# A change to a kernel

A Trainium2 kernel in Tile. Each change is traced through the code before it is run; then its result is given, and at the end why.

## The inputs

From the reference program:

~~~python
D_MODEL = 1024
BATCH = 1
SEQ = 1024
DEPTH = 1
GRID_W = 64
CTX_LEN = 256
HEAD_DIM = 64
N_Q_HEADS = 8
N_KV_HEADS = 2
GROUP = N_Q_HEADS // N_KV_HEADS
WINDOW = 128
BLOCK = 128
ROPE_THETA = 10000.0
N_FOURIER_GROUPS = 4
FOURIER_GROUP_CH = 128
FOURIER_W = N_FOURIER_GROUPS * FOURIER_GROUP_CH
Q_W = N_Q_HEADS * HEAD_DIM
KV_W = N_KV_HEADS * HEAD_DIM
IN_W = Q_W + 2 * KV_W + FOURIER_W + 2 * D_MODEL
D_FF = 2816
CONV_WIDTH = 3
EPS = 1e-6
NEG = -1e30
kernel_name = "hybrid_swa_fnet_convffn_dit_block"
_drawn_inputs = setup_inputs
def setup_inputs(seed: int = 0) -> dict:
    key = jax.random.key(seed)
    ks = jax.random.split(key, 19)
    f32 = jnp.float32
    D = D_MODEL
    def nrm(k, shape, s):
        return jax.random.normal(k, shape, f32) * s
    return {
        'x': nrm(ks[0], (BATCH, SEQ, D), 1.0),
        'c': nrm(ks[1], (BATCH, D), 1.0),
        'ctx': nrm(ks[2], (BATCH, CTX_LEN, D), 1.0),
        'c_ctx': nrm(ks[3], (D,), 1.0),
        'w_mod': nrm(ks[4], (DEPTH, D, 6 * D), 0.5 * D ** -0.5),
        'b_mod': nrm(ks[5], (DEPTH, 6 * D), 0.01),
        'g_pre1': 1.0 + nrm(ks[6], (DEPTH, D), 0.05),
        'g_post1': 1.0 + nrm(ks[7], (DEPTH, D), 0.05),
        'g_pre2': 1.0 + nrm(ks[8], (DEPTH, D), 0.05),
        'g_post2': 1.0 + nrm(ks[9], (DEPTH, D), 0.05),
        'w_in': nrm(ks[10], (DEPTH, D, IN_W), D ** -0.5),
        'sink': nrm(ks[11], (DEPTH, N_Q_HEADS), 0.5),
        'w_pa': nrm(ks[12], (DEPTH, Q_W, D), Q_W ** -0.5),
        'w_pf': nrm(ks[13], (DEPTH, FOURIER_W, D), FOURIER_W ** -0.5),
        'w_out': nrm(ks[14], (DEPTH, D, D), D ** -0.5),
        'w_up': nrm(ks[15], (DEPTH, D, 2 * D_FF), D ** -0.5),
        'conv_w': nrm(ks[16], (DEPTH, CONV_WIDTH, D_FF), CONV_WIDTH ** -0.5),
        'conv_b': nrm(ks[17], (DEPTH, D_FF), 0.01),
        'w_down': nrm(ks[18], (DEPTH, D_FF, D), D_FF ** -0.5),
    }
def setup_inputs(seed=0):
    import zlib
    import numpy as np
    out = dict(_drawn_inputs(seed))
    spreads = {}
    factors = {'b_mod': 3.678,
     'g_pre1': 3.364,
     'g_post1': 3.702,
     'g_pre2': 2.998,
     'g_post2': 3.798,
     'sink': 64.0,
     'conv_b': 28.297}
    for name, (base, spread) in spreads.items():
        noise = np.random.default_rng([zlib.crc32(name.encode()), seed]).standard_normal(out[name].shape)
        drawn = base * np.exp(spread * noise) if base else spread * noise
        out[name] = __import__('jax').numpy.asarray(drawn.astype(out[name].dtype))
    for name, factor in factors.items():
        out[name] = (out[name] * factor).astype(out[name].dtype)
    return out
~~~

## The kernel

This version passes the check below. Parts that the changes do not touch are left out, as marked.

~~~python
import math
from contextlib import ExitStack
import numpy as np
import concourse.bass as bass
import concourse.tile as tile
from concourse import mybir
from concourse._compat import with_exitstack
F = mybir.dt.float32
R = mybir.dt.float32r
AF = mybir.ActivationFunctionType
ALU = mybir.AluOpType
AX = mybir.AxisListType
P = 128
D = 1024
S = 1024
L = 256
NT = S // P
KT = D // P
# ... lines 19 to 30 left out
def block_kernel(ctx: ExitStack, tc: tile.TileContext, t: dict, out: bass.AP, dbg: dict):
    nc = tc.nc
    PSUM = bass.MemoryType.PSUM
    def pool(name, bufs=1, side=None, space=None):
# ... lines 35 to 39 left out
        return tc.alloc_tile_pool(name=name, bufs=bufs, reuse_waits="tile", **kw) if space != bass.MemoryType.DRAM else tc.alloc_tile_pool(name=name, bufs=bufs, space=space)
# ... lines 41 to 45 left out
    def s(name, dtype=F):
        return spool.tile([P, 512], dtype, tag="s", name=name, bufs=40)
# ... lines 48 to 50 left out
    def tt(out, a, b, op, eng=None):
        return (eng or nc.vector).tensor_tensor(out=out, in0=a, in1=b, op=op)
    def add(out, a, b, eng=None):
        return tt(out, a, b, ALU.add, eng)
    def sub(out, a, b, eng=None):
        return tt(out, a, b, ALU.subtract, eng)
    def mul(out, a, b, eng=None):
        return tt(out, a, b, ALU.mult, eng)
    def split(hi, lo, src, lo_eng=None):
        copy(hi, src)
        sub(lo, src, fbits(hi), lo_eng)
    def mm3(ps, a, b, start, stop):
        (ah, al), (bh, bl) = a, b
        nc.tensor.matmul(ps, ah, bh, start=start, stop=False, skip_group_check=True)
        nc.tensor.matmul(ps, ah, bl, start=False, stop=False, skip_group_check=True)
        nc.tensor.matmul(ps, al, bh, start=False, stop=stop, skip_group_check=True)
# ... lines 67 to 72 left out
    ax = const.tile([P, 2, KT], F, name="ax")
    sx = const.tile([P, 2, KT], F, name="sx")
    a2 = const.tile([P, KT], F, name="a2")
    s2 = const.tile([P, KT], F, name="s2")
# ... lines 77 to 85 left out
    def tiny(name, n, bufs=4, dtype=F):
        return small.tile([P, n], dtype, tag=f"ty{n}", name=name, bufs=bufs)
    def rstd_of(parts, name, fill=None):
        v = tiny(f"v{name}", 1, 16)
        add(v, parts[:, 0:1], parts[:, 1:2])
        nc.vector.tensor_scalar(out=v, in0=v, scalar1=1.0 / D, scalar2=EPS, op0=ALU.mult, op1=ALU.add)
# ... lines 92 to 98 left out
        nc.vector.scalar_tensor_tensor(out=n1, in0=r, scalar=v, in1=r, op0=ALU.mult, op1=ALU.mult)
        nc.vector.tensor_scalar(out=n1, in0=n1, scalar1=-0.5, scalar2=1.5, op0=ALU.mult, op1=ALU.add)
# ... lines 101 to 103 left out
    def rstd_steps(parts, name):
        v, sq, r, n1, r2 = (tiny(f"{n}{name}", 1, 16) for n in ("v", "sq", "r", "n1", "r2"))
        def one():
            add(v, parts[:, 0:1], parts[:, 1:2])
            nc.vector.tensor_scalar(out=v, in0=v, scalar1=1.0 / D, scalar2=EPS, op0=ALU.mult, op1=ALU.add)
            nc.scalar.activation(out=sq, in_=v, func=AF.Sqrt)
        def two():
            nc.vector.reciprocal(out=r, in_=sq)
            nc.vector.scalar_tensor_tensor(out=n1, in0=r, scalar=v, in1=r, op0=ALU.mult, op1=ALU.mult)
            nc.vector.tensor_scalar(out=n1, in0=n1, scalar1=-0.5, scalar2=1.5, op0=ALU.mult, op1=ALU.add)
# ... lines 114 to 123 left out
    MOV = {"P1": "B11", "P2": "B21", "P3": "B22", "P4": "T4n", "P5": "T1", "P6": "T2", "P7": "T3"}
    OPS = ("B11", "B21", "T2", "T1", "T3", "T4n", "B22")
    def hb_tiles(hp, ops, n, ta="ha", tb="hb"):
        res = {}
        for o in ops:
            a = [hp.tile([P, 3, 512], R, tag=ta, name=f"{o}a{i}", bufs=n) for i in range(2)]
            b = [hp.tile([P, 1, 512], R, tag=tb, name=f"{o}b{i}", bufs=n) for i in range(2)]
            res[o] = list(zip(a, b))
        return res
    def hb_puts(hb, o, srcs, eng=None):
        for i, ks in ((0, slice(0, 3)), (1, slice(3, 4))):
            for c, src in srcs.items():
                split(*(x[i][:, :, c * P:(c + 1) * P] for x in hb[o]), src.rearrange("p (k n) -> p k n", k=4)[:, ks, :], eng)
    def hb_part(hb, o, cs, k0, k1, eng=None):
        for c, src in cs.items():
            for i, (a, b) in enumerate(((0, 3), (3, 4))):
                a, b = max(a, k0), min(b, k1)
                if a < b:
                    split(*(x[i][:, a - 3 * i:b - 3 * i, c * P:(c + 1) * P] for x in hb[o]),
                          src[:, a * P:b * P].rearrange("p (k n) -> p k n", n=P), eng)
    def moving(hb):
        return {o: [[a[:, 0, :], a[:, 1, :], a[:, 2, :], b[:, 0, :]] for a, b in hb[o]] for o in hb}
    START = [(j, p) for p in ("P1", "P2", "P5", "P6", "P7") for j in range(3)] + [(0, "P4"), (0, "P3")]
    STA = {"P1": "A11", "P2": "A12", "P3": "S4", "P4": "A22", "P5": "S1", "P6": "S2", "P7": "S3"}
    BANK = {"P1": "X", "P6": "X", "P7": "X", "P4": "X", "P5": "Y", "P3": "Y", "P2": "Z"}
    FIRST = {"P1", "P5", "P2"}
    def wino_items(n, start=()):
        items = list(start)
        for i in range(n + 1):
            for p in ("P1", "P2", "P4", "P3", "P6", "P5", "P7"):
                j = i - 1 if p in ("P4", "P3") else i
                if 0 <= j < n and (j, p) not in items:
                    items.append((j, p))
# ... lines 157 to 163 stand in the diff
            ld, _, nm, _, nk = pairs[j]
            parts = ld[p]
            w = nk * P
            if len(parts) == 1:
                st[j][STA[p]] = s(f"r{p}_{nm}")[:, :w]
                load(out=st[j][STA[p]], in_=parts[0])
                return
            if 2 * w <= 512:
                both = s(f"b{p}_{nm}", R)
                st[j][p] = both[:, :w], both[:, w:2 * w]
            else:
                st[j][p] = s(f"h{p}_{nm}", R)[:, :w], s(f"l{p}_{nm}", R)[:, :w]
            for x, src in zip(st[j][p], parts):
                load(out=fbits(x), in_=src)
        def do_load(j, keys=("A11", "A21", "A12", "A22")):
            ld, _, nm, _, nk = pairs[j]
            for k in keys:
                if k not in st[j]:
                    st[j][k] = s(f"{k}_{nm}")[:, :nk * P]
                    ld(k, st[j][k])
        def do_add(j, o):
            d, nm, w = st[j], pairs[j][2], pairs[j][4] * P
            if o in d:
# ... lines 187 to 202 stand in the diff
            nm, w = pairs[j][2], pairs[j][4] * P
            st[j][p] = (s(f"h{p}_{nm}", R)[:, :w], s(f"l{p}_{nm}", R)[:, :w])
            split(*st[j][p], st[j][STA[p]], eng)
            if not ready(j):
                rest(j)
        def rest(j):
            if "P1" in st[j] and "S3" in st[j]:
                do_add(j, "S2")
                if "P2" in st[j]:
                    do_add(j, "S4")
        def do_mm(j, p, ks=None):
            d, (_, _, nm, hb, nk) = st[j], pairs[j]
            b = BANK[p]
# ... lines 216 to 218 left out
            bh, bl = hb[MOV[p]]
            for k in ks or range(nk):
                mm3(d[b], (hi[:, k * P:(k + 1) * P], lo[:, k * P:(k + 1) * P]), (bh[k], bl[k]),
                    p in FIRST and k == 0, k == nk - 1)
        def do_evac(j, p):
            d, ev, nm = st[j], pairs[j][1], pairs[j][2]
            if p in ("P1", "P6", "P7"):
                d["s" + p] = s(f"sn{p}_{nm}")
                copy(d["s" + p], d["X"])
            q = {"P2": (11, "Z", "sP1"), "P3": (12, "Y", "sP6"), "P4": (21, "X", None), "P7": (22, "Y", "sP7")}.get(p)
            return ev(q[0], d[q[1]], d.get(q[2])) if q else None
        def do_hi(j, p):
            if p in st[j] or ("half", p) in st[j]:
                return
            nm, w = pairs[j][2], pairs[j][4] * P
            st[j]["half", p] = (s(f"h{p}_{nm}", R)[:, :w], s(f"l{p}_{nm}", R)[:, :w])
            copy(st[j]["half", p][0], st[j][STA[p]])
        def do_lo(j, p):
            if p in st[j]:
                return
            st[j][p] = hi, lo = st[j].pop(("half", p))
            sub(lo, st[j][STA[p]], fbits(hi))
            if not ready(j):
                rest(j)
        due = {}
        def at_item(k, *fns):
            due.setdefault(k, []).extend(fns)
        def flush(k):
            fns = due.pop(k, [])
# ... lines 248 to 253 left out
        def ahead(k):
            for i in range(k + 1, min(k + 12, m)):
                j, p = items[i]
                if ready(j):
                    if i <= k + (9 if len(pairs[j][0][p]) == 1 else 6) and (j, p) not in seen["l"]:
# ... lines 259 to 263 left out
            for i in range(k + 1, min(k + 6, m)):
                j = items[i][0]
                if not ready(j) and j not in seen["a"]:
                    seen["a"].add(j)
                    do_add(j, "S1")
                    do_add(j, "S3")
                    rest(j)
            for n, fn in ((4, do_lo), (5, do_hi)):
                for i in range(k + 1, min(k + n, m)):
                    if fn is do_lo and ("half", items[i][1]) not in st[items[i][0]] and items[i][1] not in st[items[i][0]]:
                        do_hi(*items[i])
                    fn(*items[i])
        def run2(k0, k1):
            for k in range(k0, k1):
                for h in hooks.get(k, ()):
                    h()
                ahead(k)
                flush(k)
                j, p = items[k]
                do_mm(j, p)
                d, ev, nm = st[j], pairs[j][1], pairs[j][2]
                if p in ("P1", "P6", "P7"):
                    d["s" + p] = s(f"sn{p}_{nm}")
                    copy(d["s" + p], d["X"])
                    if ready(j):
                        at_item(k + 1, lambda ev=ev, q={"P1": 11, "P6": 12, "P7": 22}[p], x=d["s" + p]: ev(q, None, x))
                q = {"P2": (11, "Z", "sP1"), "P3": (12, "Y", "sP6"), "P4": (21, "X", None), "P7": (22, "Y", "sP7")}.get(p)
# ... lines 291 to 294 left out
        m = len(items)
        def lead(k):
            for ahead, what in ((11, "l"), (5, "a"), (3, "c")):
                if 0 <= k + ahead < m:
                    j, p = items[k + ahead]
# ... lines 300 to 304 left out
                    elif j not in seen[what]:
# ... lines 306 to 308 left out
                        else:
                            do_add(j, "S1")
                            do_add(j, "S3")
                            rest(j)
        def main(k):
            do_mm(*items[k])
            with tc.high_priority(offset=300):
                post[k + 1] = do_evac(*items[k])
            after(k)
        def after(k):
# ... lines 319 to 324 left out
        def run(k0, k1):
            for k in range(k0, k1):
                for h in hooks.get(k, ()):
                    h()
                lead(k)
                if k >= 0:
                    main(k)
            if k1 == m:
                after(m)
        def mm(k, ks=None):
            do_mm(*items[k], ks)
        def evac(k, late=False):
            post[k + 1] = do_evac(*items[k])
            if not late:
                after(k)
        def evac2(k):
            do_evac(*items[k])
        if slots:
            return run2, ahead, flush, due, do_load, do_conv, do_add, mm, evac2, st
        return run, lead, main, do_load, do_conv, do_add, mm, evac, after, st
    psA = pool("psA", 1, space=PSUM)
    def ps(name):
        return psA.tile([P, 512], F, tag="ps", name=name, bufs=8)
    for r0 in range(0, VROWS, P):
# ... lines 349 to 351 left out
        pv = ps(f"pv{r0}")
# ... lines 353 to 355 left out
    nc.scalar.activation(out=small.tile([P, 1], F, name="warm"), in_=sv[:, 0:1], func=AF.Sqrt, scale=0.0)
    mul(sv, sv, vec[:, VC:VC + 16])
    hbp = pool("hb1", 1, side="right")
    hb = hb_tiles(hbp, ("B11", "T1"), 4, "ga", "gb")
    misc = pool("miscW", 1, side="left")
    sv32 = misc.tile([P, KT, 32], F, name="sv32")
# ... lines 362 to 368 left out
    def wm_load(k, c0):
        wm = misc.tile([P, 512], F, tag="wm", name=f"wm{c0}_{k}", bufs=6)
# ... lines 371 to 381 left out
    def wm_stage(q):
        for k in range(KT):
            i = q % 2 * 8 + k
            if i == 15:
                a = misc.tile([P, 512], F, tag="wm", name=f"wm{q}", bufs=6)
            else:
                if i % 3 == 0:
                    st_.append(hbp.tile([P, 3, 512], F, tag="ha", name=f"ws{q}{i}", bufs=10))
# ... lines 390 to 400 left out
    def x_norm(tk, fill=()):
# ... lines 402 to 440 left out
    def x_first(tk, ks=range(4), kh=0, eng=None):
# ... lines 442 to 523 left out
    mov = moving(hb)
    def w_in_pair(c1, c2, post, nm):
        return (w_quads(w_in, c1, c2), raw_evac(post, nm), nm, mov, 4)
    def g_pair(j):
        return w_in_pair(GA0 + j * P, GF0 + j * P, post_g(j), f"g{j}")
    pairs = []
    for j in range(6):
        pairs.append(g_pair(j))
        if j == 2:
            pairs.append(w_in_pair(K0, V0, post_kv, "kv"))
        if j in (2, 4):
            pairs.append(w_in_pair(Q0 + (j - 2) * P, Q0 + (j - 1) * P, post_q(j - 2), f"q{j - 2}"))
    pairs += [w_in_pair(F0 + j * P, F0 + (j + 1) * P, post_f(j), f"f{j}") for j in (0, 2)]
    pairs += [g_pair(j) for j in (6, 7)]
    items = wino_items(len(pairs), START)
    hooks = {}
    def at(k, *fns):
        hooks.setdefault(k, []).extend(fns)
    def gate_rows(i, h):
# ... lines 543 to 547 left out
        def done(rows):
            bt, gp = gtr[i, h]
            pg = ps(f"pg{i}{h}")
# ... lines 551 to 557 left out
    def col_vec(w, h):
        def done(rows):
            pc = ps(f"pc{w}{h}")
# ... lines 561 to 565 left out
            else:
                add(a2[:, ks], pc[:, :4], vec[:, VSC2 + h * 4:VSC2 + h * 4 + 4])
                nc.vector.scalar_tensor_tensor(out=a2[:, ks], in0=a2[:, ks], scalar=1.0, in1=vec[:, VG2 + h * 4:VG2 + h * 4 + 4],
                                               op0=ALU.add, op1=ALU.mult)
# ... lines 570 to 574 left out
    def ada_load(g, ks, spare=True):
        for k in ks:
            if k < 6 and spare:
                if k % 3 == 0:
                    st_.append(hbp.tile([P, 3, 512], F, tag="ha", name=f"wa{g}{k}", bufs=10))
# ... lines 580 to 583 left out
    def ada_rows(g, half):
        if half == 0:
            rowp[g] = ps(f"ar{g}")
# ... lines 587 to 601 left out
    for g in (6, 7):
        k0 = 28 + (g - 6) * 10
        for k in range(KT):
# ... lines 605 to 613 left out
    def ctx_norm(i):
        xt = cxt[i]
        ss = tiny(f"css{i}", 2, 8)
        for h in range(2):
            junk = s(f"jc{i}{h}")
            nc.scalar.activation(out=junk, in_=xt[h], func=AF.Square, accum_out=ss[:, h:h + 1])
# ... lines 620 to 622 left out
    def ctx_turn(i):
        for kh, pt in enumerate(transpose8(cxt[i], ps, f"c{i}")):
            for k in range(4):
# ... lines 626 to 630 left out
                if kh == 0:
                    nc.scalar.activation(out=o, in_=pt[:, k * P:(k + 1) * P], func=AF.Identity, scale=a, bias=b)
                else:
                    nc.vector.tensor_scalar(out=o, in0=pt[:, k * P:(k + 1) * P], scalar1=a, scalar2=b, op0=ALU.mult, op1=ALU.add)
    def ctx_split():
        for j in range(4):
            hc[j] = (s(f"hch{j}", R), s(f"hcl{j}", R))
# ... lines 638 to 642 left out
    def fold_group(g):
# ... lines 644 to 649 left out
        sub(tu[:, g:g + 1], pt_[:, o:o + 1], pt_[:, o + 1:o + 2])
        sub(tu2[:, g:g + 1], pt_[:, o + 2:o + 3], pt_[:, o + 3:o + 4])
# ... lines 652 to 654 left out
        sub(fo[:, 1:], f0[:, 1:], f1[:, :0:-1])
# ... lines 656 to 658 left out
        for w, src in enumerate((fe, fo)):
            d = s(f"fd{g}{w}")
            for e, op in enumerate((add, sub) if w == 0 else (sub, add)):
# ... lines 662 to 667 left out
    NI = len(items)
    where = {it: k for k, it in enumerate(items)}
    NP = len(pairs)
# ... lines 671 to 673 left out
    def ctx_kv():
        pkv = [ps(f"pkv{m}") for m in range(2)]
        for j in range(4):
            wh, wl = wkv[j]
            for k in range(2):
                for m in range(2):
                    o = k * 256 + m * P
                    mm3(pkv[m][:, :L], (wh[:, o:o + P], wl[:, o:o + P]), tuple(x[:, k * L:(k + 1) * L] for x in hc[j]),
                        j == 0 and k == 0, j == 3 and k == 1)
        kcs.append(s("kcs", R))
# ... lines 684 to 686 left out
    kx = where[NP - 5, "P1"] - 14
# ... lines 688 to 692 left out
    def late_loads(i):
# ... lines 694 to 703 left out
        elif i == 2:
            for j in range(4):
                wr = wkv[j]
                wkv[j] = (s(f"wkvh{j}", R), s(f"wkvl{j}", R))
                split(*wkv[j], wr)
        elif i == 3:
            for h in range(2):
                vT.append(s(f"vT{h}"))
                load(out=vT[h], in_=v_d[:, h * 512:(h + 1) * 512])
        else:
            for j in range(2):
                dtr[0, j] = s(f"dt0{j}")
# ... lines 716 to 722 stand in the diff
        wm_stage(0)
        wm_stage(1)
        for j in range(3):
            pre(j, ("A11",))
        wm_stage(2)
        wm_stage(3)
        x_load(4)
        x_load(5)
        pre(0, ("A12",))
        x_load(6)
        x_load(7)
        pre(1, ("A12",))
        pre(2, ("A12",))
        for j in range(3):
            pre(j, ("A21", "A22"))
        rope_load()
        hb.update(hb_tiles(hbp, [o for o in OPS if o not in hb], 10))
        mov.update(moving(hb))
        for tk in range(2):
            x_square(tk)
        x_norm(0)
        for tk in range(2, 4):
            x_square(tk)
        for tk in range(2):
# ... lines 747 to 752 left out
        for tk in range(2, 4):
# ... lines 754 to 769 left out
        hb_part(hb, "B11", {c: hraw[c, 0] for c in (0, 2, 1, 3)}, 0, 2)
        mod_rows(1, range(8))
        ada_load(0, range(KT))
        conv(0, "P1")
        mm(0, range(2))
        mod_copy(1)
        conv(1, "P1")
        mod_turn(1)
        mod_vec(1)
        for tk in range(4):
            x_first(tk, (2, 3), 0, alt_(tk))
        mm(1, range(2))
        conv(2, "P1")
        hb_part(hb, "B11", {c: hraw[c, 0] for c in (0, 2, 1, 3)}, 2, 4)
        mm(2, range(2))
        mod_rows(2, range(8))
        ada_load(1, range(KT))
# ... lines 787 to 798 left out
        ada_load(2, range(KT))
        hb_part(hb, "B21", b21, 0, 2)
        conv(0, "P2")
# ... lines 802 to 806 left out
        def turn(tk, kh):
            p_ = ps(f"ptx{tk}{kh}")
# ... lines 809 to 811 left out
        def t1(c, eng=None):
            sub(hraw[c, 0], hraw[c + 4, 0], hraw[c, 0], eng)
        for c in range(4):
            x_second(c, (2, 3), engs[c])
        hb_part(hb, "B21", b21, 2, 4)
        mm(3)
        x_norm(4)
        for tk in (4, 5):
            x_scale(tk, 0, nc.vector)
        conv(1, "P2")
        x_square(6)
        x_square(7)
        for tk in (4, 5):
            turn(tk, 0)
        conv(2, "P2")
        mm(4)
        x_norm(6)
        for tk in (6, 7):
            x_scale(tk, 0, nc.vector)
        for tk in (4, 5):
            x_first(tk, range(4), 0, alt_(tk))
        ada_rows(0, 0)
        for tk in (6, 7):
            turn(tk, 0)
        for tk in (6, 7):
# ... lines 837 to 839 left out
        for c in range(4):
            t1(c)
        sums(0, "S1")
        hb_puts(hb, "T1", {c: hraw[c, 0] for c in range(4)})
        conv(0, "P5")
        ada_copy(0)
        ada_load(3, range(KT))
        for tk in range(4, 8):
# ... lines 848 to 851 left out
        ada_load(4, range(KT))
        for tk in (4, 5):
            turn(tk, 1)
        for j in range(3):
            evac(j)
        for j in range(3, 6):
            evac(j, True)
        sums(1, "S1")
        conv(1, "P5")
        for tk in (4, 5):
            x_first(tk, range(4), 1)
        mm(6)
        for tk in (6, 7):
            turn(tk, 1)
        sums(2, "S1")
        conv(2, "P5")
        for tk in (6, 7):
# ... lines 869 to 871 left out
        for j in range(3):
            sums(j, "S3")
            sums(j, "S2")
        conv(0, "P6")
        mm(8)
        ada_rows(2, 1)
        for c in range(4):
            sub(hraw[c, 0], hraw[c + 4, 1], hraw[c, 0])
        hb_puts(hb, "T2", {c: hraw[c, 0] for c in range(4)})
        ada_copy(2)
        ada_load(5, range(KT))
        ada_rows(3, 0)
        ada_rows(3, 1)
        conv(1, "P6")
        conv(2, "P6")
# ... lines 887 to 889 left out
        for j in range(4, 9):
            after(j)
        evac(9)
        for c in range(4):
            sub(hraw[c + 4, 0], hraw[c + 4, 1], hraw[c + 4, 0])
        mm(10)
        ada_rows(4, 1)
        hb_puts(hb, "T3", {c: hraw[c + 4, 0] for c in range(4)})
        mm(11)
        ada_rows(5, 0)
        for j in range(3):
            conv(j, "P7")
        ada_copy(4)
        evac(10)
        evac(11)
        for c in range(4):
            sub(hraw[c, 0], hraw[c, 1], hraw[c, 0])
        for k in range(-12, 12):
            lead(k)
        mm(12)
        ada_rows(5, 1)
        hb_puts(hb, "T4n", {c: hraw[c, 0] for c in range(4)})
# ... lines 912 to 1052 left out
    class Unit:
# ... lines 1054 to 1091 left out
        def turn(self, j):
# ... lines 1093 to 1095 left out
            self.parts[j] = (m2(f"ph{self.nm}{j}", R), m2(f"pl{self.nm}{j}", R))
# ... lines 1097 to 1118 left out
    def merge_w(w, j, nm, eng=nc.gpsimd, raw=None):
        if raw is None:
            raw = merge_raw(w, j, nm)
        hi, lo = s(f"wh{nm}{j}", R), s(f"wl{nm}{j}", R)
# ... lines 1123 to 1125 left out
    def pf_load(i):
        j, h = divmod(i, 2)
        if j < KT:
# ... lines 1129 to 1132 left out
    def pf_weights(j):
        if j < KT:
            pfw[j] = merge_w(t["w_pf"], j, "pf", raw=pfw[j])
    pfp = {}
    def pf_tile(i, ks):
# ... lines 1138 to 1141 left out
        for k in ks:
            mm3(pfp[i], (hi[:, k * P:(k + 1) * P], lo[:, k * P:(k + 1) * P]), four[k, h], k == 0, k == 3)
# ... lines 1144 to 1147 left out
    def att_split(h, js=range(4)):
        for j in js:
            kv, k = divmod(j, 2)
            ah[j, h] = (s(f"ah{j}{h}", R), s(f"al{j}{h}", R))
# ... lines 1152 to 1178 left out
    PA = ((0, 0), (1, 0), (0, 1), (1, 1)) + tuple((j, h) for j in range(2, KT) for h in range(2))
    pal, msp = {}, {}
# ... lines 1181 to 1184 left out
    def pa_tile(j, h, pp):
        hi, lo = paw[j]
        if (j, h) not in pal:
            pa_load(j, h, so)
        sg, mf = pal[j, h]
        for k in range(4):
            mm3(pp, (hi[:, k * P:(k + 1) * P], lo[:, k * P:(k + 1) * P]), ah[k, h], k == 0, k == 3)
        mul(sg, pp, sg)
        add(mf, mf, sg, nc.gpsimd)
        alloc = (lambda n: s(n, R)) if j < 2 else (lambda n: o2(n, "ms", 24))
        msp[j, h] = (alloc(f"mh{j}{h}"), alloc(f"ml{j}{h}"))
        split(*msp[j, h], mf)
    U = [(b, kv) for b in range(NT) for kv in range(NKV)]
    NU = len(U)
    def unit(i):
        if 0 <= i < NU and isinstance(U[i], tuple):
# ... lines 1201 to 1267 left out
    for i in range(EARLY):
        pa_tile(*PA[i], psB.tile([P, 1024], F, tag="ss", name=f"pa{i}", bufs=2)[:, :512])
    for jh in PA[2:5]:
        pa_load(*jh, s)
    att_split(1, range(2, 4))
    pa_load(*PA[5], s)
    miscA.release()
    psB.release()
    mid.release()
    psC = pool("psC", 1, space=PSUM)
    def ps(name):
        return psC.tile([P, 512], F, tag="ps", name=name, bufs=8)
    hbl = pool("hbl", 1, side="left")
# ... lines 1281 to 1287 stand in the diff
    wo, w0s = {}, []
    def wo_load(k, h):
        raw = s(f"wor{k}{h}")
# ... lines 1291 to 1297 stand in the diff
            wo[k, h] = (o2(f"woh{k}{h}", "w1", 16), o2(f"wol{k}{h}", "w1", 16))
        split(*wo[k, h], raw)
    for i, (j, h) in enumerate(PA):
        if i % 2 == 0 and 4 <= i // 2 + 4 < KT:
            paw[i // 2 + 4] = merge_w(t["w_pa"], i // 2 + 4, "pa")
# ... lines 1303 to 1321 stand in the diff
            load(out=xr[tk][i], in_=x_in[tk * P:(tk + 1) * P, i * 512:(i + 1) * 512])
    def x1_store(tk):
        for h in range(2):
            store(out=x1_d[tk * P:(tk + 1) * P, h * 512:(h + 1) * 512], in_=xr[tk][h])
    def y_norm(tk, n, fill=()):
        fill = list(fill)
        def between():
            if fill:
                fill.pop(0)()
        ss = ssy[:, tk, 2 * n[0]:2 * n[0] + 2 * len(n)]
        v, sq, r, n1 = (tiny(f"{q}y{tk}{n[0]}", 2, 8)[:, :len(n)] for q in ("v", "sq", "r", "n1"))
        add(v, ss[:, 0::2], ss[:, 1::2])
        nc.vector.tensor_scalar(out=v, in0=v, scalar1=1.0 / D, scalar2=EPS, op0=ALU.mult, op1=ALU.add)
        nc.scalar.activation(out=sq, in_=v, func=AF.Sqrt)
        between()
        nc.vector.reciprocal(out=r, in_=sq)
        mul(n1, r, r)
        mul(n1, n1, v)
        nc.vector.tensor_scalar(out=n1, in0=n1, scalar1=-0.5, scalar2=1.5, op0=ALU.mult, op1=ALU.add)
        mul(r, r, n1)
        for f in fill:
            f()
# ... lines 1344 to 1358 stand in the diff
            h2[tk, kh] = s(f"h2{tk}{kh}")
    def y_affine(tk, kks, eng):
        for kk in kks:
            kh, c = kk // 4, slice(kk % 4 * P, kk % 4 * P + P)
            o, i, a, b = h2[tk, kh][:, c], pt[tk][kh][:, c], a2[:, kk:kk + 1], s2[:, kk:kk + 1]
            if eng is None:
# ... lines 1365 to 1377 stand in the diff
    place = {c0 + k: (c, k) for c, (c0, nk) in enumerate(CH) for k in range(nk)}
    def split_early(c, p):
        return p in ("P1", "P2", "P4") or c == 0
    g_d = {(c, p): [dscr(f"g_d{c}{p}{i}", [NT // 2, P, nk * P]) for i in range(2 if split_early(c, p) else 1)]
           for c, (_, nk) in enumerate(CH) for p in STA}
    kept = {}
    def g_store(f, p, *parts):
        c, k = place[f % HF]
        for d, x in zip(g_d[c, p], parts):
            store(out=d[:, :, k * P:(k + 1) * P].rearrange("m p t -> p m t"), in_=x.rearrange("p (m t) -> p m t", t=P))
    def g_ready(f, p, src):
        hi, lo = s(f"gh{p}{f}", R), s(f"gl{p}{f}", R)
        copy(hi, src)
        return [(1, lambda: sub(lo, src, fbits(hi)) and None), (3, lambda: g_store(f, p, fbits(hi), fbits(lo)))]
    def g_sums(f):
# ... lines 1393 to 1397 left out
        return [(0, step("P5", add, s1, a21, a22)), (0, step("P7", sub, a21, a11, a21)),
                (1, step("P6", sub, a11, s1, a11)), (3, step("P3", sub, a12, a12, a11))]
    def up_pair(i, f):
        gt = {}
        def finish():
            u = ubuf[i % 2]
            cw = [vec[:, VCW + w * NF + f:VCW + w * NF + f + 1] for w in range(3)]
            tb = miscF[0].tile([P, S], F, tag="tb", name=f"tb{f}", bufs=2)
            def scale():
                nc.scalar.activation(out=tb, in_=u[:, 1:1025], func=AF.Identity, scale=cw[1], bias=vec[:, VCB + f:VCB + f + 1])
            def conv():
                nc.vector.scalar_tensor_tensor(out=tb, in0=u[:, 0:1024], scalar=cw[0], in1=tb, op0=ALU.mult, op1=ALU.add)
                nc.vector.scalar_tensor_tensor(out=tb, in0=u[:, 2:1026], scalar=cw[2], in1=tb, op0=ALU.mult, op1=ALU.add)
# ... lines 1411 to 1416 left out
            if f < HF:
                rest = [(4, lambda: g_ready(f, "P1", gt[0]))]
            else:
                rest = [(4, lambda: g_ready(f, "P2", gt[0])), (4, lambda: g_ready(f, "P4", gt[1])), (5, lambda: g_sums(f))]
            scale()
            return [(1, conv), (2, silu), (3, gate)] + rest
# ... lines 1423 to 1447 left out
    def d_place(c, o):
        slot = (c * 7 + OPS.index(o)) % 9
        parts = []
        for i in range(2):
            if slot < 7:
                hp, n = (hbl, 4) if slot < 2 else (hbp, 10)
                a = hp.tile([P, 3, 512], R, tag="ha", name=f"d{o}{c}{i}", bufs=n)
                parts.append([a[:, k, :] for k in range(3)])
            else:
                hp, n = (hbl, 4) if slot == 7 and i == 0 else (hbp, 10)
                parts.append([hp.tile([P, 1, 512], R, tag="hb", name=f"d{o}{c}{i}{k}", bufs=n)[:, 0, :] for k in range(3)])
        dmov[c][o] = parts
    def d_prep(c, jl):
        raw, nk = {}, CH[c][1]
        i0 = pos[jl, "P1"]
# ... lines 1463 to 1468 left out
        def put_low(o, n, k):
            sub(dmov[c][o][1][k], raw[n][k], fbits(dmov[c][o][0][k]))
        def diff(d, a, b, k, eng=None):
            if d not in raw:
                raw[d] = [s(f"d{d}{c}{i}") for i in range(nk)]
            sub(raw[d][k], raw[a][k], raw[b][k], eng)
# ... lines 1475 to 1481 left out
        for k in range(nk):
            split_at(i0 + (1 if first else -4) + k, "B11", "11", k)
            split_at(i0 + (3 if first else -1) + k, "B21", "21", k)
# ... lines 1485 to 1489 left out
            split_at(i0 + (7, 5)[not first] + k, "T1", "11", k)
# ... lines 1491 to 1496 left out
    ssd = small.tile([P, NT, 2], F, tag="ssd", name="ssd")
    x1t = {}
    def y_tile(i, n):
        if len(yd) < 3:
            return s(f"yd{i}{n}")
        return miscD[0].tile([P, 512], F, tag="yd", name=f"yd{i}{n}", bufs=13)
    def d_square(i, n):
        nc.scalar.activation(out=s(f"jd{i}{n}"), in_=yd[i, n], func=AF.Square, accum_out=ssd[:, i, n:n + 1])
    def d_gate(i, n):
        mul(yd[i, n], yd[i, n], G2[n], nc.gpsimd)
    def d_out(i, n, r, y=None):
        nc.vector.scalar_tensor_tensor(out=yd[i, n], in0=yd[i, n] if y is None else y, scalar=r, in1=x1t[i, n], op0=ALU.mult, op1=ALU.add)
# ... lines 1509 to 1514 left out
    def down_pair(c, m):
        last = c == len(CH) - 1
        ld = {p: [d[m] for d in g_d[c, p]] for p in STA}
        half = set()
        def finish(i, n):
            first = i not in half
            half.add(i)
            if not first and m == NT // 2 - 1:
# ... lines 1523 to 1532 left out
        def ev(q, pst, sn):
            i, n = m + NT // 2 * (q // 10 - 1), q % 10 - 1
            if c == 0:
                if pst is not None:
                    yd[i, n] = y_tile(i, n)
                    if sn is None:
                        copy(yd[i, n], pst)
                    else:
                        add(yd[i, n], pst, sn)
                return None
            y = yd[i, n]
            if pst is None:
                add(y, y, sn, nc.gpsimd)
                if last and q == 11:
                    x1_load(m)
                    x1_load(m + NT // 2)
                return None
# ... lines 1550 to 1557 stand in the diff
    for c in range(len(CH)):
        for m in range(NT // 2):
            ev, ld = down_pair(c, m)
            pairs.append((ld, ev, f"d{c}{m}", dmov[c], CH[c][1]))
    items = wino_items(len(pairs), START)
    pos = {it: k for k, it in enumerate(items)}
    hooks = {}
    for c in range(len(CH)):
        d_prep(c, NF + 4 * c - 1)
    def swap_misc():
        miscF[0].release()
        miscD.append(pool("miscD", 1, side="left"))
    def load_g2():
        for h in range(2):
            G2.append(s(f"G2{h}"))
# ... lines 1573 to 1660 stand in the diff
            u = miscF[0].tile([P, S + 2], F, tag=f"u{i}", name=f"u{i}")
# ... lines 1662 to 1689 stand in the diff
        evac(8)
        hb_puts(hb, "T3", {c: h2[c + 4, 0] for c in range(4)})
        for j in range(3):
            conv(j, "P7")
# ... lines 1694 to 1700 stand in the diff
        mm(13)
        hb_puts(hb, "T4n", {c: h2[c, 0] for c in range(4)})
        hb_puts(hb, "B22", {c: h2[c + 4, 1] for c in range(4)})
# ... lines 1704 to 1709 stand in the diff
        d_square(i1, 0)
        d_gate(i1, 0)
        flush(M)
        for k in (1, 2):
            flush(M + k)
        assert not due, sorted(due)
        d_square(i0, 1)
        y01 = s("y01")
        mul(y01, yd[i0, 1], G2[1], nc.gpsimd)
        v, sq, r, n1 = (tiny(f"{n}dl", 2, 8) for n in ("v", "sq", "r", "n1"))
        add(v, ssd[:, i0::NT // 2, 0], ssd[:, i0::NT // 2, 1])
        nc.vector.tensor_scalar(out=v, in0=v, scalar1=1.0 / D, scalar2=EPS, op0=ALU.mult, op1=ALU.add)
        nc.scalar.activation(out=sq, in_=v, func=AF.Sqrt)
# ... lines 1723 to 1725 left out
        nc.vector.tensor_scalar(out=n1, in0=n1, scalar1=-0.5, scalar2=1.5, op0=ALU.mult, op1=ALU.add)
        mul(r, r, n1)
        for i, n in ((i1, 1), (i1, 0), (i0, 0), (i0, 1)):
            w = i // (NT // 2)
# ... lines 1730 to 1732 left out
    hbl.release()
# ... lines 1734 to 1773 left out
def _arrays(a):
# ... lines 1775 to 1786 left out
    out.update(_tables())
    return {k: np.ascontiguousarray(v) for k, v in out.items()}
def kernel(**inputs):
    import concourse.bacc as _bacc
    from concourse.bass_utils import run_bass_kernel_spmd as _run
    a = _arrays({k: np.asarray(v) for k, v in inputs.items()})
    nc = _bacc.Bacc("TRN2", target_bir_lowering=False, num_devices=1, dynamic_dma_scratch_size=2048)
    t = {k: nc.dram_tensor(f"in_{k}", v.shape, mybir.dt.from_np(v.dtype), kind="ExternalInput").ap() for k, v in a.items()}
# ... lines 1795 to 1797 left out
    r = _run(nc, [{f"in_{k}": v for k, v in a.items()}], core_ids=[0])
    return r.results[0]["out_0"].reshape(1, S, D)
~~~

## The check

Each version is built for the chip and then run in the instruction-level simulator with its race detector on. The run must end, and the outputs must be finite and agree with the reference within bounds. A version can fail by a data race, a semaphore race, a deadlock, NaN or inf, wrong values, a read of memory that it has not written, or a refusal by the build. The simulator fills memory that was never written with NaN and refuses most reads of bytes that still belong to an earlier tile. Tile gives a tile its slot at its first write; tiles of one tag take their slots in the order in which the code first writes them, while other ready work may be reordered; a deadlock over slots is found when the kernel is built.

## Change 1, to the kernel above

~~~diff
--- before.py
+++ after.py
@@ -157,7 +157,7 @@
         return items
     def wino(pairs, items, psf, hooks, slots=False, seng=None):
         st = [dict() for _ in pairs]
-        seng = seng or nc.gpsimd
+        seng = seng or [nc.gpsimd]
         def ready(j):
             return isinstance(pairs[j][0], dict)
         def do_fetch(j, p):
@@ -187,16 +187,16 @@
                 return
             if o == "S1":
                 d[o] = s(f"{o}_{nm}")[:, :w]
-                add(d[o], d["A21"], d["A22"], seng)
+                add(d[o], d["A21"], d["A22"], seng[0])
             elif o == "S3":
                 d[o] = d["A21"]
-                sub(d[o], d["A11"], d["A21"], seng)
+                sub(d[o], d["A11"], d["A21"], seng[0])
             elif o == "S2":
                 d[o] = d["A11"]
-                sub(d[o], d["S1"], d["A11"], seng)
+                sub(d[o], d["S1"], d["A11"], seng[0])
             else:
                 d[o] = d["A12"]
-                sub(d[o], d["A12"], d["S2"], seng)
+                sub(d[o], d["A12"], d["S2"], seng[0])
         def do_conv(j, p, eng=None):
             if p in st[j]:
                 return
@@ -716,7 +716,7 @@
                 load(out=dtr[0, j], in_=t["dft"][0, j * P:(j + 1) * P, :])
     c128, alt = [], []
     at(NI - 14, lambda: late_loads(0))
-    run, lead, main, pre, conv, sums, mm, evac, after, st = wino(pairs, items, ps, hooks, seng=nc.vector)
+    run, lead, main, pre, conv, sums, mm, evac, after, st = wino(pairs, items, ps, hooks, seng=[nc.vector])
     with tc.manual_schedule():
         for tk in range(4):
             x_load(tk)
@@ -1281,7 +1281,7 @@
     miscO = pool("miscO", 1, side="left")
     G1 = [miscO.tile([P, 512], F, tag=f"G1{h}", name=f"G1{h}") for h in range(2)]
     def so(name):
-        return miscO.tile([P, 512], F, tag="so", name=name, bufs=9)
+        return miscO.tile([P, 512], F, tag="so", name=name, bufs=11)
     ow = pool("ow", 1, side="right")
     def o2(name, tag, n):
         return ow.tile([P, 512], R, tag=tag, name=name, bufs=n)
@@ -1291,7 +1291,8 @@
         load(out=raw, in_=t["w_out"][k * P:(k + 1) * P, h * 512:(h + 1) * 512])
         if h == 0:
             if k == 0:
-                w0 = [hbl.tile([P, 3, 512], R, tag="ha", name=f"w0a{i}", bufs=4)[:, j, :] for i in range(4) for j in range(3)]
+                w0 = [hbl.tile([P, 3, 512], R, tag="ha", name=f"w0a{i}", bufs=4) for i in range(4)]
+                w0 = [w0[i][:, j, :] for i in range(4) for j in range(3)]
                 w0s.extend(w0 + [hbl.tile([P, 1, 512], R, tag="hb", name=f"w0b{i}", bufs=4)[:, 0, :] for i in range(4)])
             wo[k, h] = (w0s[2 * k], w0s[2 * k + 1])
         else:
@@ -1303,19 +1304,19 @@
         if i >= EARLY:
             pa_tile(j, h, ps(f"pa{j}{h}"))
         wo_load(i % KT, i // KT)
-    h2, y0, zn, xr = {}, {}, {}, {}
+    h2, zn, xr = {}, {}, {}
     ssy = small.tile([P, NT + 1, 4], F, tag="ssy", name="ssy")
     yp, ry, pt = {}, {}, {}
     for h in range(2):
         load(out=G1[h], in_=gt_d[0, :, h * 512:(h + 1) * 512])
     def y_mm(tk, h, ks=range(KT)):
         if ks[0] == 0:
-            yp[tk] = ps(f"y{tk}{h}")
+            yp[tk, h] = ps(f"y{tk}{h}")
         ts_ = slice((tk % 4) * P, (tk % 4) * P + P)
         for k in ks:
-            mm3(yp[tk], tuple(x[:, ts_] for x in msp[k, tk // 4]), wo[k, h], k == 0, k == KT - 1)
+            mm3(yp[tk, h], tuple(x[:, ts_] for x in msp[k, tk // 4]), wo[k, h], k == 0, k == KT - 1)
     def y_square(tk, h):
-        nc.scalar.activation(out=so(f"jy{tk}{h}"), in_=yp[tk], func=AF.Square, accum_out=ssy[:, tk, h:h + 1])
+        nc.scalar.activation(out=so(f"jy{tk}{h}"), in_=yp[tk, h], func=AF.Square, accum_out=ssy[:, tk, h:h + 1])
     def xr_load(tk):
         xr[tk] = [so(f"xr{tk}{i}") for i in range(2)]
         for i in range(2):
@@ -1344,15 +1345,18 @@
         for i, q in enumerate(n):
             ry[tk - q, q] = r[:, i:i + 1]
     def y_gate(tk, h):
-        z = s(f"z{tk}{h}")
+        z = so(f"z{tk}{h}")
         zn[tk, h] = z
-        nc.vector.scalar_tensor_tensor(out=z, in0=(y0[tk], yp[tk])[h], scalar=ry[tk, 0], in1=G1[h], op0=ALU.mult, op1=ALU.mult)
+        nc.vector.scalar_tensor_tensor(out=z, in0=yp[tk, h], scalar=ry[tk, 0], in1=G1[h], op0=ALU.mult, op1=ALU.mult)
     def y_res(tk, h, eng):
         add(xr[tk][h], xr[tk][h], zn[tk, h], eng)
     def x_sq(tk, h):
         nc.scalar.activation(out=zn[tk, h], in_=xr[tk][h], func=AF.Square, accum_out=ssy[:, tk + 1, 2 + h:3 + h])
-    def z_scale(tk, h, eng):
-        eng.tensor_scalar(out=zn[tk, h], in0=xr[tk][h], scalar1=ry[tk, 1], scalar2=1.0, op0=ALU.mult, op1=ALU.mult)
+    def z_scale(tk, h, eng=None):
+        if eng is None:
+            nc.scalar.activation(out=zn[tk, h], in_=xr[tk][h], func=AF.Copy, scale=ry[tk, 1])
+        else:
+            eng.tensor_scalar(out=zn[tk, h], in0=xr[tk][h], scalar1=ry[tk, 1], scalar2=1.0, op0=ALU.mult, op1=ALU.mult)
     def y_turn(tk):
         pt[tk] = transpose8([zn[tk, h] for h in range(2)], ps, f"z{tk}")
         for kh in range(2):
@@ -1365,13 +1369,6 @@
                 nc.scalar.activation(out=o, in_=i, func=AF.Identity, scale=a, bias=b)
             else:
                 eng.tensor_scalar(out=o, in0=i, scalar1=a, scalar2=b, op0=ALU.mult, op1=ALU.add)
-    for tk in range(NT):
-        y_mm(tk, 0)
-        y_square(tk, 0)
-        y0[tk] = s(f"y0{tk}")
-        nc.vector.tensor_copy(y0[tk], yp[tk])
-        if tk >= NT - 2:
-            xr_load(tk - NT + 2)
     miscF, ubuf = [], []
     HF = NF // 2
     CH = [(0, HF % 3)] + [(c, 3) for c in range(HF % 3, HF, 3)]
@@ -1550,8 +1547,7 @@
             add(y, y, pst)
             return finish(i, n) if last else None
         return ev, ld
-    hb = hb_tiles(hbl, ("B11", "B21"), 4)
-    mov = moving(hb)
+    hb, mov = {}, {}
     START = [(j, p) for p, n in (("P1", 3), ("P2", 2), ("P5", 3), ("P6", 3), ("P7", 3)) for j in range(n)] + [(0, "P4"), (0, "P3"), (1, "P4")]
     pairs = [(w_quads(t["w_up"], f * P, FF + f * P), up_pair(i, f), f"u{f}", mov, 4)
              for i, f in enumerate(f for r in range(HF) for f in (r, r + HF))]
@@ -1573,88 +1569,107 @@
             load(out=G2[h], in_=gt_d[1, :, h * 512:(h + 1) * 512])
     at(pos[NF - 1, "P3"] + 6, swap_misc)
     at(pos[NF + 12, "P1"], load_g2)
-    run, ahead, flush, due, pre, conv, sums, mm, evac, st = wino(pairs, items, ps, hooks, True)
+    seng = [nc.vector]
+    run, ahead, flush, due, pre, conv, sums, mm, evac, st = wino(pairs, items, ps, hooks, True, seng)
     with tc.manual_schedule():
-        for tk in range(NT):
-            last = tk == NT - 1
-            if 1 <= tk < NT - 1:
-                xr_load(tk + 1)
-            if tk >= 2:
-                x1_store(tk - 2)
-            if 2 <= tk < 5:
-                pre(tk - 2, ("A11",))
-            if tk == 5:
-                for j in range(2):
-                    pre(j, ("A12",))
-            if tk >= 6:
-                pre(tk - 6, ("A21", "A22"))
-            y_mm(tk, 1, range(7))
-            if tk >= 2:
-                y_turn(tk - 2)
-            y_mm(tk, 1, range(7, KT))
-            y_square(tk, 1)
-            if tk >= 2:
-                y_affine(tk - 2, range(6, 8), nc.vector)
-            y_norm(tk, (0, 1) if tk else (0,))
-            if tk >= 2:
-                y_affine(tk - 2, range(6), None)
-            if tk:
-                for h in range(2):
-                    z_scale(tk - 1, h, nc.gpsimd)
-            if last:
-                break
+        V = nc.vector
+        def t1(c):
+            sub(h2[c, 0], h2[c + 4, 0], h2[c, 0])
+        def t2(c):
+            sub(h2[c, 0], h2[c + 4, 1], h2[c, 0])
+        def t3(c):
+            sub(h2[c + 4, 0], h2[c + 4, 1], h2[c + 4, 0])
+        def t4(c):
+            sub(h2[c, 0], h2[c, 1], h2[c, 0])
+        def y_new(tk):
             for h in range(2):
                 y_gate(tk, h)
-                y_res(tk, h, nc.vector)
-            if 3 <= tk:
-                hb_puts(hb, "B11", {tk - 3: h2[tk - 3, 0]})
-                hb_puts(hb, "B21", {tk - 3: h2[tk - 3, 1]}, nc.gpsimd)
-            if tk >= 4:
-                conv(tk - 4, "P1")
-            x_sq(tk, 0)
-            x_sq(tk, 1)
+                y_res(tk, h, V)
+                x_sq(tk, h)
+        xr_load(0)
+        for tk in range(6):
+            xr_load(tk + 1)
+            if tk:
+                x1_store(tk - 1)
+            if 1 <= tk < 4:
+                pre(tk - 1, ("A11", "A21"))
+            if 2 <= tk < 4:
+                pre(tk - 2, ("A22",))
+            y_mm(tk, 0)
+            y_square(tk, 0)
+            y_mm(tk, 1, range(6))
+            if tk:
+                y_turn(tk - 1)
+            y_mm(tk, 1, range(6, KT))
+            if tk:
+                y_affine(tk - 1, range(4), V)
+                y_affine(tk - 1, range(4, 8), None)
+            y_square(tk, 1)
+            y_norm(tk, (0,))
+            y_new(tk)
+            y_norm(tk + 1, (1,))
+            for h in range(2):
+                z_scale(tk, h, V)
+            if 2 <= tk < 5:
+                conv(tk - 2, "P1")
+            if 2 <= tk < 4:
+                sums(tk - 2, "S1")
+        xr_load(7)
+        x1_store(5)
+        for j in range(2):
+            pre(j, ("A12",))
+        y_mm(6, 0)
+        y_square(6, 0)
+        y_mm(7, 0, range(6))
+        y_turn(5)
+        y_mm(7, 0, range(6, KT))
+        y_affine(5, range(4), V)
+        y_affine(5, range(4, 8), None)
+        y_square(7, 0)
+        hb.update(hb_tiles(hbl, ("B11", "B21"), 4))
+        hb_puts(hb, "B11", {c: h2[c, 0] for c in range(4)})
+        y_mm(6, 1)
+        y_square(6, 1)
+        y_norm(6, (0,))
+        y_new(6)
+        y_mm(7, 1)
         ow.release()
         hbp = pool("hb2", 1, side="right")
         hb.update(hb_tiles(hbp, OPS[2:], 10))
         mov.update(moving(hb))
-        def t1(c, eng=None):
-            sub(h2[c, 0], h2[c + 4, 0], h2[c, 0], eng)
-        def t2(c, eng=None):
-            sub(h2[c, 0], h2[c + 4, 1], h2[c, 0], eng)
+        x1_store(6)
+        pre(2, ("A12", "A22"))
+        hb_puts(hb, "B21", {c: h2[c, 1] for c in range(4)})
+        y_square(7, 1)
         mm(0)
-        pre(2, ("A21", "A22"))
-        for h in range(2):
-            y_gate(7, h)
-            y_res(7, h, nc.vector)
-        x_sq(7, 0)
+        y_norm(7, (0, 1), [lambda: conv(0, "P2")])
+        z_scale(6, 0)
+        z_scale(6, 1)
+        y_new(7)
         mm(1, range(2))
         y_turn(6)
         mm(1, range(2, 4))
-        t1(0, nc.gpsimd)
-        t1(1, nc.gpsimd)
-        conv(0, "P2")
-        x_sq(7, 1)
-        y_norm(8, (1,), [lambda: y_affine(6, (4, 5), nc.vector)])
-        for c in range(4):
-            y_affine(6, (c,), None)
-        z_scale(7, 0, nc.vector)
-        z_scale(7, 1, nc.gpsimd)
-        y_affine(6, (6, 7), nc.vector)
-        x1_store(6)
         x1_store(7)
+        t1(0)
+        t1(1)
+        y_norm(8, (1,))
+        y_affine(6, range(4), None)
+        z_scale(7, 0, V)
+        z_scale(7, 1)
         conv(1, "P2")
         mm(2)
+        y_affine(6, range(4, 8), None)
+        t1(2)
+        hb_puts(hb, "T1", {0: h2[0, 0], 1: h2[1, 0]})
+        mm(3)
         y_turn(7)
-        mm(3)
-        hb_puts(hb, "T1", {0: h2[0, 0], 1: h2[1, 0]})
-        sums(0, "S1")
-        t1(2, nc.gpsimd)
-        y_affine(7, range(4), None)
-        y_affine(7, range(4, 8), nc.vector)
+        mm(4)
+        y_affine(7, (0, 1), None)
+        y_affine(7, (2, 3), V)
         t1(3)
-        mm(4)
+        hb_puts(hb, "T1", {2: h2[2, 0], 3: h2[3, 0]})
         conv(0, "P5")
-        hb_puts(hb, "T1", {2: h2[2, 0], 3: h2[3, 0]})
+        y_affine(7, range(4, 8), None)
         miscO.release()
         miscF.append(pool("miscF", 1, side="left"))
         for i in range(2):
@@ -1662,28 +1677,27 @@
             nc.gpsimd.memset(u[:, 0:1], 0.0)
             nc.gpsimd.memset(u[:, S + 1:S + 2], 0.0)
             ubuf.append(u)
-        for j in range(1, 3):
-            sums(j, "S1")
         conv(1, "P5")
+        sums(2, "S1")
         conv(2, "P5")
         for j in range(3):
             evac(j)
         mm(5)
+        evac(3)
+        for c in range(4):
+            t2(c)
         for j in range(3):
             sums(j, "S3")
             sums(j, "S2")
-        evac(3)
+        conv(0, "P6")
         mm(6)
         evac(4)
-        for c in range(4):
-            t2(c)
-        conv(0, "P6")
         hb_puts(hb, "T2", {c: h2[c, 0] for c in range(4)})
         mm(7)
         conv(1, "P6")
         conv(2, "P6")
         for c in range(4):
-            sub(h2[c + 4, 0], h2[c + 4, 1], h2[c + 4, 0])
+            t3(c)
         mm(8)
         mm(9)
         mm(10)
@@ -1694,7 +1708,7 @@
         evac(9)
         evac(10)
         for c in range(4):
-            sub(h2[c, 0], h2[c, 1], h2[c, 0], nc.gpsimd)
+            t4(c)
         ahead(10)
         mm(11)
         mm(12)
@@ -1704,6 +1718,7 @@
         for k in range(11, 14):
             ahead(k)
             evac(k)
+        seng[0] = nc.gpsimd
         M = len(items)
         run(14, M)
         i0, i1 = NT // 2 - 1, NT - 1
~~~

### Trace

1. The diff, hunk by hunk.
 - `wino`: `seng` becomes a one-element list, read as `seng[0]` in four sums of `do_add`.
 - First `wino` call: passes `[nc.vector]`.
 - `so` tag: `bufs` 9 to 11, so `miscO` gains 4 KiB per partition.
 - `wo_load`: twelve `ha` tile calls become four tiles with three slices each.
 - `y0` goes; `yp` is keyed `[tk, h]`; `y_gate` reads `yp[tk, h]`; z moves from tag `s` to `so`.
 - `z_scale`: gains a ScalarE form with `AF.Copy`.
 - The early loop of `y_mm(tk, 0)` with its copies is removed.
 - `hb, mov` start empty; `B11`, `B21` are made later in `hbl`.
 - The last `manual_schedule` head is rewritten: loads, norms, turns, sums, conversions, PSUM tag `ps` (8), tags `s` (40), `so` (11), `ty2` (8).
 - `seng[0] = nc.gpsimd` before `run(14, M)`.

2. Does the list reach the closure? `seng = seng or [nc.gpsimd]` keeps the caller's object. The later store changes what `do_add` reads when called from `run`. Both calls pass lists, and the sums read SBUF `s` tiles on either engine, so GpSimd touches no PSUM. Closed.

3. Does `miscO` fit? Tag `so` is 11 × 2048 = 22,528 bytes and `G1` 4,096, together 26,624. Tag `yd` in `miscD` is 13 × 2048 = 26,624, also a left pool beside `hbl`. On the right, `ow` shows 24 + 16 tiles of 2,048 = 81,920 bytes; `hb2` is 10 × 6,144 + 10 × 2,048 = 81,920. The later phase, with `miscD`, `hbl` and `hb2`, therefore already carries the same printed footprint as the enlarged phase. No overflow follows.

4. Four `w0a` tiles with 3 slices give 12 entries, and four `w0b` give 16, indexed `2 * k` and `2 * k + 1` for k 0 to 7. Before, twelve tiles shared four slots: that count could only work where reordered matmuls of eight open banks retired weights early. Now four tiles sit in four slots and are all kept, as the in-order schedule needs. Their last reader is `y_mm(7, 0, range(6, KT))`. `B11` takes two `ha` slots and is first written after that; `B21` takes the other two. The `hb` tag counts likewise: 4 old, then 4 new. Closed.

5. PSUM slots, in code order. In trip tk the live tiles are `yp[tk,0]`, `yp[tk,1]` and the two transposes of tk-1: 4. After the loop: `yp[6,0]`, `yp[7,0]`, two of `pt[5]`, then `yp[6,1]`, `yp[7,1]`: at most 6. `mm(0)` adds X0. After `y_new(7)` the y banks are free. `mm(1)` and `mm(2)` make X1, X2 beside `pt[6]`: 5. `mm(3)` adds Z0 after `y_affine(6, range(4, 8), None)`. `y_turn(7)` adds 2 and `mm(4)` Z1: with `pt[6]` released, 7. `mm(5)` adds Y0 after the last `y_affine(7, ...)`: X0-2, Z0-1, Y0 = 6. Then Y1 and Y2 bring 8 at most, with Z0 released by `evac(3)`. No tile waits for a later release.

6. Is each bank filled before it is read? `yp[tk, h]` is set where `ks[0] == 0`; `range(6)` then `range(6, KT)` continues with start only at k = 0. `y_turn` between them writes other tiles, and two live tiles never share a bank, so `first_mm` clears nothing of an open group; the Trainium skill (PSUM) says the clear covers the whole bank on the quadrants written. `y_square` of each half follows its k = 7.

7. Tag `so`. Trip 0: xr0, xr1 = 4, jy 1, then z0 2: 6 with jy gone. Trip 3: `xr_load(4)` gives xr2, xr3, xr4 = 6 with z2 2: 8; `x1_store(2)` releases xr2; jy makes 7; `y_turn(2)` ends z2. After trip 5: xr5, xr6, z5, then `xr_load(7)`: 8. `x1_store(5)` brings 6, jy 7. Then xr6, xr7, z6 = 6; `z_scale(6, ...)` ends xr6; z7: 6. All are below 11. Closed.

8. Tag `s`, the riskiest count. Four `msp` pairs (8 tiles) for j < 2 are live at the start; the h = 0 half ends at trip 3.
 - End of trip 3: `msp` down to 4 after the matmuls, h2 of 0..2 = 6, A11 3, A21 3, A22 2, P1 pairs 4, S1 2.
 - After the trips: msp 4, h2 10, A11 3, A21 3, A22 2, P1 6, S1 2 = 30; two A12 and h2[5] make 34.
 - `y_mm(7, 1)` ends msp, leaving 30; `pre(2, ("A12", "A22"))` makes 32; `mm(0)` 30; `conv(0, "P2")` 32; `y_turn(6)` 34; `mm(1)` 32; `conv(1, "P2")` 34; `mm(2)` 32; `mm(3)` 30; `y_turn(7)` 32; `mm(4)` 30.
 - `conv(0, "P5")` 32, `conv(1, "P5")` 34, `sums(2, "S1")` 35, `conv(2, "P5")` 37, then `evac(0)` to `evac(2)` write three `sP1`: 40.
 Does 40 block? Exactly 40 slots exist, so the last first write takes the last one. `mm(5)` then frees two: 38. `conv(0, "P6")` is now before `mm(6)`: 38 + 2 = 40 even if `evac(3)` freed nothing. Sums S3, S2 are in place, and S1 ends after S2 and its conversion. `mm(6)` frees two more. The tile that `evac(3)` writes lies in left-out lines of `up_pair`; that call stood before `mm(6)` in the old order too, and the printed count leaves room of two there. No cycle shown.

9. Norm values. `y_norm(tk, (0,))` reads columns 0:2 of row tk, written by both `y_square`. `y_norm(tk + 1, (1,))` reads columns 2:4 of row tk+1, written by `x_sq(tk, h)`, and stores `ry[tk, 1]`. `y_norm(7, (0, 1))` reads row 7 columns 0:4: `y_square(7, *)` and `x_sq(6, *)`, both earlier; it gives `ry[7, 0]` and `ry[6, 1]`. `y_norm(8, (1,))` uses row 8 of 9. Tag `ty2` takes four per norm in eight slots; the previous r ends at `y_gate` or `z_scale` before a third norm needs its slot.

10. Moving operands. `t1(0)`, `t1(1)` need h2[4,0], h2[5,0], done. `B11` reads h2[0..3,0] before any `t1`. `t1(2)` follows `y_affine(6, range(4), None)`; `t1(3)` follows both halves of `y_affine(7, 0..3)`. `T1` is complete before `mm(5)`; `t2` comes after it and after h2[7,1]; `T2` is put before `mm(8)`. `t3` and `t4` keep the old operands, and `t4` follows the `T2` put. `mov.update` precedes `mm(0)`. `B21` precedes `mm(3)`. Values agree.

11. Weights. `pre` covers A11, A21 for j 0..2, A22 for 0, 1 then 2, A12 for 0, 1 then 2. `sums(0, "S1")` in trip 2 follows `pre(0, ("A22",))`; `sums(1, "S1")` in trip 3 likewise. `sums(j, "S2")` overwrites A11 after `conv(j, "P1")`. S4 is left to `rest`, which adds it in `conv(j, "P6")` for j 0 and 1, whose P2 is already converted.

12. `z_scale` on ScalarE: out and in are SBUF fp32, and scale is a `[P, 1]` column; the Trainium skill (ScalarE) gives scale as an immediate or a per-partition pointer, and lists copy as filler in every set. Special operand handling for Copy is mentioned without a refusal of a pointer scale. A small residual risk.

13. Pool ends. `ow.release()` follows `y_mm(7, 1)`, the last reader of tags `ms` and `w1`. `miscO.release()` follows `y_turn(7)` and `x1_store(7)`. Every xr is loaded once and stored once: 0..4 in trips, 5, 6, 7 after. The removed loop's `xr_load(0)` returns before the trips and `xr_load(1)` in trip 0.

14. Weighing. No certain fault appears. The riskiest new access is `conv(0, "P6")` moved ahead of `mm(6)` with 40 slots; `mm(5)`, freeing the P5 pair, closes it. Next come the space of `miscO`, matched by `miscD`, and the Copy scale. The forecast is a pass.

Verdict before the run: it passes the check (chance of passing: 85 in 100).

### Result

The version passed the check. It also gave the right result on a Trainium2 chip.

## Why change 1 passed

A near version deadlocked:

~~~text
DeadlockException: Deadlock detected!
Tile w0a1_5821 (needed by I-5866, InstTensorCopy from kernel.py::60) is waiting for a slot of tag 'ha' of pool 'hbl' (bufs=4); all of that tag's slots are held by w0a0_5817, w0a0_5818, w0a0_5819, w0a1_5820.
If the tiles on a line above must be live at the same time, raise bufs= for their tag or give some of them another tag.
  line 1813, in kernel: with tile.TileContext(nc, schedule_with_timeline_sim=True) as tc:
~~~

From that version to this one:

~~~diff
--- before.py
+++ after.py
@@ -1292,5 +1292,6 @@
         if h == 0:
             if k == 0:
-                w0 = [hbl.tile([P, 3, 512], R, tag="ha", name=f"w0a{i}", bufs=4)[:, j, :] for i in range(4) for j in range(3)]
+                w0 = [hbl.tile([P, 3, 512], R, tag="ha", name=f"w0a{i}", bufs=4) for i in range(4)]
+                w0 = [w0[i][:, j, :] for i in range(4) for j in range(3)]
                 w0s.extend(w0 + [hbl.tile([P, 1, 512], R, tag="hb", name=f"w0b{i}", bufs=4)[:, 0, :] for i in range(4)])
             wo[k, h] = (w0s[2 * k], w0s[2 * k + 1])
@@ -1547,9 +1548,5 @@
             return finish(i, n) if last else None
         return ev, ld
-    for tk in range(2):
-        y_mm(tk, 0)
-        y_square(tk, 0)
-    hb = hb_tiles(hbl, ("B11", "B21"), 4)
-    mov = moving(hb)
+    hb, mov = {}, {}
     START = [(j, p) for p, n in (("P1", 3), ("P2", 2), ("P5", 3), ("P6", 3), ("P7", 3)) for j in range(n)] + [(0, "P4"), (0, "P3"), (1, "P4")]
     pairs = [(w_quads(t["w_up"], f * P, FF + f * P), up_pair(i, f), f"u{f}", mov, 4)
@@ -1630,4 +1627,5 @@
         y_affine(5, range(4, 8), None)
         y_square(7, 0)
+        hb.update(hb_tiles(hbl, ("B11", "B21"), 4))
         hb_puts(hb, "B11", {c: h2[c, 0] for c in range(4)})
         y_mm(6, 1)
@@ -1645,5 +1643,5 @@
         y_square(7, 1)
         mm(0)
-        y_norm(7, (0, 1), [lambda: t1(0)])
+        y_norm(7, (0, 1), [lambda: conv(0, "P2")])
         z_scale(6, 0)
         z_scale(6, 1)
@@ -1653,13 +1651,13 @@
         mm(1, range(2, 4))
         x1_store(7)
+        t1(0)
         t1(1)
-        y_norm(8, (1,), [lambda: y_affine(6, (0,), V)])
-        y_affine(6, range(4, 8), None)
+        y_norm(8, (1,))
+        y_affine(6, range(4), None)
         z_scale(7, 0, V)
         z_scale(7, 1)
-        conv(0, "P2")
         conv(1, "P2")
         mm(2)
-        y_affine(6, range(1, 4), V)
+        y_affine(6, range(4, 8), None)
         t1(2)
         hb_puts(hb, "T1", {0: h2[0, 0], 1: h2[1, 0]})
~~~

The easiest place to break was the weight block of `wo_load`. The rule, in line with the message: every `tile()` call is its own tile, takes a slot of its tag at its first write, and gives it up only after its last access, read or write.

The near version's comprehension calls `hbl.tile` once per `(i, j)`: twelve `ha` tiles on four slots. The message names the holders: three `w0a0` tiles and one `w0a1`, that is `w0s[0]` to `w0s[3]`, the weights of k = 0 and 1. The waiter, the next `w0a1`, is `w0s[4]`, the high part for k = 2.

That version ran only `for tk in range(2)` of `y_mm(tk, 0)` ahead of `manual_schedule`; the `y_mm(tk, 0)` calls inside it, which the diff leaves as they are for all eight rows, read k = 0 and 1 again, in written order, behind matmuls that need k = 2. The four slots therefore could never come free.

In the kernel before the change the same twelve calls likely survived because all eight `y_mm(tk, 0)` stood outside `manual_schedule`: eight banks could be open, so k = 0 and 1 could finish for every row first.

Here `w0 = [w0[i][:, j, :] for i in range(4) for j in range(3)]` slices four tiles, so all sixteen entries stay resident in eight slots, four `ha` and four `hb`.

The trace in hindsight. The forecast was right. Step 4 decided it, and explained the old twelve-tile form.

Step 4 is false in "Their last reader is `y_mm(7, 0, range(6, KT))`": `ha` holds k = 0 to 5, last read by `y_mm(7, 0, range(6))`.

Step 5 overcounts in "8 at most, with Z0 released": without Z0, three X, Z1 and three Y make 7, and only 6 if `evac(4)`, which stands before `mm(7)`, ends Z1 as `evac(3)` ends Z0.

Step 8 is false in "38 + 2 = 40": `sums(j, "S2")` ends three S1 tiles before `conv(0, "P6")`, so the printed count is 38 - 3 + 2 = 37. The real peak of 40 is at the three evacuations. Step 14 repeats that misplaced risk.

Steps 5 and 8 leaned on left-out lines of `up_pair`. The pass settles the doubt about a column scale with `AF.Copy`, and the space question of step 3.

To carry over. When a loop that read shared weights moves into a fixed order, count `tile()` calls, not distinct names or slices, against `bufs`, and check that every tile still to be read again has its own slot.
